# A change to a kernel

A Trainium2 kernel in raw Bass. Each change is traced through the code before it is run; then its result is given, and at the end why.

## The inputs

From the reference program:

~~~python
D_MODEL = 1024
BATCH = 1
SEQ = 256
DEPTH = 2
N_HEADS = 16
HEAD_DIM = D_MODEL // N_HEADS
MOBA_BLOCK = 256
MOBA_TOPK = 3
Q_CHUNK = 32
ROPE_THETA = 10000.0
RWKV_HEAD = 64
RWKV_HEADS = D_MODEL // RWKV_HEAD
DECAY_LORA = 64
AAA_LORA = 64
GATE_LORA = 128
LNX_EPS = 64e-5
D_FF = ((8 * D_MODEL // 3 + 127) // 128) * 128
CONV_WIDTH = 3
N_MIXERS = 2
N_ATTN_LAYERS = (DEPTH + N_MIXERS - 1) // N_MIXERS
N_RWKV_LAYERS = DEPTH // N_MIXERS
RMS_EPS = 1e-6
_first_inputs = first_inputs
_narrow_inputs = first_inputs
CHUNK = 64
Q_BLOCK = 128
MEM_LEN = 256
ROPE_THETA_2 = 500000.0
LN_EPS = 1e-5
DEEPNORM_ALPHA = (2.0 * DEPTH) ** 0.25
DEEPNORM_BETA = (8.0 * DEPTH) ** -0.25
DIFF_HEADS = 8
DIFF_HEAD_DIM = 64
DIFF_ROPE_DIM = DIFF_HEAD_DIM // 4
MLA_HEADS = 8
MLA_Q_RANK = 256
MLA_KV_RANK = 256
MLA_ROPE_DIM = 32
MLA_NOPE_DIM = 96
MLA_V_DIM = 128
IDX_HEADS = 16
IDX_DIM = 64
IDX_ROPE_DIM = IDX_DIM // 4
IDX_TOPK_MAX = 256
MEM_HEADS = 4
N_GROUPS = 4
EXPERTS_PER_GROUP = 4
def setup_inputs(seed=0):
    out = dict(first_inputs(seed))
    for name, value in second_inputs(seed + 1).items():
        if name != "x":
            out[name + "_2"] = value
    return out
def setup_inputs(seed=0):
    import zlib
    import numpy as np
    out = dict(_drawn_inputs(seed))
    spreads = {}
    factors = {'a_lambda_2': 8.0,
     'a_subln_g_2': 8.0,
     'b_q_norm_g_2': 8.0,
     'b_kv_norm_g_2': 8.0,
     'moe_b_group_2': 8.0,
     'moe_b_expert_2': 8.0}
    for name, (base, spread) in spreads.items():
        noise = np.random.default_rng([zlib.crc32(name.encode()), seed]).standard_normal(out[name].shape)
        drawn = base * np.exp(spread * noise) if base else spread * noise
        out[name] = jnp.asarray(drawn.astype(out[name].dtype))
    for name, factor in factors.items():
        out[name] = (out[name] * factor).astype(out[name].dtype)
    return out
~~~

## The kernel

This version passes the check below. Parts that the changes do not touch are left out, as marked.

~~~python
import math
from collections import namedtuple
from contextlib import ExitStack, contextmanager
import numpy as np
import concourse.bass as bass
from concourse import mybir
F32 = mybir.dt.float32
F32R = mybir.dt.float32r
I32 = mybir.dt.int32
ALU = mybir.AluOpType
ACT = mybir.ActivationFunctionType
AX = mybir.AxisListType.X
P = 128
SEQ = 256
D = 1024
T = SEQ // P
KD = D // P
COLS = 512
F_FF = ((8 * D // 3 + 127) // 128) * 128
FT = F_FF // P
FU = FT // 2
N_EXPERTS, N_GROUPS, PER_GROUP, EXPERT_FF = 16, 4, 4, 512
EU = N_EXPERTS * EXPERT_FF // (2 * P)
EPG = 4
SLOTS_E = 64
# ... lines 26 to 42 left out
ROUTE = N_GROUPS + N_EXPERTS
BLK = 2048
# ... lines 45 to 54 left out
Norm = namedtuple("Norm", "kind gain bias src first")
class Signal:
    def __init__(self, sem):
        self.sem, self.base, self.count = sem, 0, 0
    def up(self, step=1, runs=1):
        self.count += step * runs
        return self.sem
    def at(self, n):
        return self.base + n
def build_program(nc, d, out):
    with ExitStack() as ctx:
        def sb(name, shape, dt=F32):
            return ctx.enter_context(nc.sbuf_tensor(name, shape, dt))
        ring = sb("ring", [P, SLOTS, UNIT])
        h = sb("h", [P, T, D])
        xT = sb("xT", [P, KD, SEQ])
# ... lines 71 to 77 left out
        stat = sb("stat", [P, 128])
        overflow = sb("overflow", [P, 1], I32)
# ... lines 80 to 101 left out
        def bank(b):
            return ps[:, b, :]
        def blk(i):
            return span(i, i + 1)
        def fill(pe, n, b=7):
            wide = ident[:].rearrange("p (o f) -> p o f", o=1).broadcast_to([P, 2, P])
            for _ in range(n):
                pe.matmul(bank(b)[:, 0:2 * P].rearrange("p (o f) -> p o f", o=2), ident[:], wide, start=True, stop=True, skip_group_check=True)
# ... lines 110 to 113 left out
        def col(name, i, n=1):
            return cols[:, COL[name] + i:COL[name] + i + n]
        signals = {}
        def sig(name):
            if name not in signals:
                signals[name] = Signal(ctx.enter_context(nc.semaphore(name)))
            return signals[name]
# ... lines 121 to 124 left out
        def link(eng, name, ins, step=1):
# ... lines 126 to 181 left out
        unscaled = []
# ... lines 183 to 186 left out
            link(dve, "dve_step", dve.scalar_tensor_tensor(x, x, scale, product, ALU.mult, ALU.add))
# ... lines 188 to 200 left out
        ms, std, rstd, shift, warm = stat[:, 2:4], stat[:, 4:6], stat[:, 6:8], stat[:, 36:38], stat[:, 38:39]
# ... lines 202 to 217 left out
                link(dve, "dve_step", dve.tensor_tensor(ms, mean, mean, ALU.mult))
# ... lines 219 to 221 left out
        def norm_dve(dve, norm):
            root, inv_ready, ready = sig("row_root"), sig("inverse_ready"), sig("normed_dve")
            mean_squares(dve, norm.kind, norm.first)
            dve.wait_ge(root.sem, root.at(1))
            if norm.kind == "ln":
                link(dve, "dve_step", dve.reciprocal(rstd, std))
                dve.scalar_tensor_tensor(shift, mean, -1.0, rstd, ALU.mult, ALU.mult).then_inc(inv_ready.up(), 1)
            else:
                dve.reciprocal(rstd, std).then_inc(inv_ready.up(), 1)
                dve.wait_ge(inv_ready.sem, inv_ready.at(1))
            for c in row_halves():
                if norm.kind == "ln":
                    ins = dve.tensor_scalar(h[:, 0, c], h[:, 0, c], mean[:, 0:1], rstd[:, 0:1], ALU.subtract, ALU.mult)
                else:
                    ins = dve.tensor_scalar(norm.src[:, 0, c], h[:, 0, c], rstd[:, 0:1], None, ALU.mult)
                ins.then_inc(ready.up(), 1)
        def norm_act(act, norm):
            ms_ready, root, inv_ready, ready = sig("mean_square"), sig("row_root"), sig("inverse_ready"), sig("normed_act")
            act.wait_ge(ms_ready.sem, ms_ready.at(1))
            act.activation(std, ms, ACT.Sqrt).then_inc(root.up(), 1)
            act.wait_ge(inv_ready.sem, inv_ready.at(1))
            for c in row_halves():
                if norm.kind == "ln":
                    ins = act.activation(h[:, 1, c], h[:, 1, c], ACT.Identity, bias=shift[:, 1:2], scale=rstd[:, 1:2])
                else:
                    ins = act.activation(norm.src[:, 1, c], h[:, 1, c], ACT.Copy, scale=rstd[:, 1:2])
                ins.then_inc(ready.up(), 1)
        def norm_pe(pe, norm, place, after):
            ready, tp = [sig("normed_dve"), sig("normed_act")], sig("transposed")
            for f in range(2):
                for t in range(T):
                    pe.wait_ge(ready[t].sem, ready[t].at(f + 1))
                    for k in range(4 * f, 4 * f + 4):
                        ins = pe.transpose(place(k)[:, t * P:(t + 1) * P], norm.src[:, t, k * P:(k + 1) * P], ident[:])
                        if t == T - 1 and k in after:
                            ins.then_inc(tp.up(after[k]), after[k])
# ... lines 258 to 262 left out
        def norm_x_act(act, norm, xs, k):
            tp, made, high, split = sig("transposed"), sig("x_made"), sig("x_high"), sig("x_split")
# ... lines 265 to 276 left out
        def norm_x_dve(dve, norm, xs, k):
            high, split = sig("x_high"), sig("x_split")
# ... lines 279 to 284 left out
        def split_norm(kind, gain, bias=None, z=None, first=False):
# ... lines 286 to 288 left out
        def norm(kind, gain, bias=None, z=None):
            norm = Norm(kind, gain, bias, z if kind == "rms" else h, False)
            def place(k):
                return bank(k // 2)[:, (k % 2) * SEQ:(k % 2 + 1) * SEQ]
            with new_block() as block:
                tp = sig("transposed")
                @block.scalar
                def _(act):
                    norm_act(act, norm)
                    for k in (0, 1, 4, 5):
                        act.wait_ge(tp.sem, tp.at((k | 1) + 1))
                        if bias is None:
                            act.activation(xT[:, k, :], place(k), ACT.Copy, scale=gain[:, k:k + 1])
                        else:
                            act.activation(xT[:, k, :], place(k), ACT.Identity, bias=bias[:, k:k + 1], scale=gain[:, k:k + 1])
                @block.vector
                def _(dve):
                    norm_dve(dve, norm)
                    for k in (2, 3, 6, 7):
                        dve.wait_ge(tp.sem, tp.at((k | 1) + 1))
                        if bias is None:
                            dve.tensor_scalar(xT[:, k, :], place(k), gain[:, k:k + 1], None, ALU.mult)
                        else:
                            dve.tensor_scalar(xT[:, k, :], place(k), gain[:, k:k + 1], bias[:, k:k + 1], ALU.mult, ALU.add)
                @block.tensor
                def _(pe):
                    fill(pe, 3)
                    norm_pe(pe, norm, place, {1: 2, 3: 2, 5: 2, 7: 2})
                    fill(pe, 4)
            if kind != "rms":
                unscaled.append(bias is not None)
        def norm_out(store):
            with new_block() as block:
                ms_ready, root, inv_ready, rows_in, done = sig("mean_square"), sig("row_root"), sig("inverse_ready"), sig("rows_loaded"), sig("rows_done")
# ... lines 323 to 349 left out
        def transpose_all(pairs, scale=None):
            with new_block() as block:
                tp, free = sig("transposed"), [sig("act_evacuated"), sig("dve_evacuated")]
# ... lines 353 to 389 left out
            link(dve, "dve_step", dve.tensor_tensor(b[:, :, half:rot], v[:, :, 0:half], wide(sin[:, half:rot]), ALU.mult))
# ... lines 391 to 401 left out
        def split_operands(bufs, width):
            close_part()
            with ExitStack() as space:
                opened[0] += 1
                yield [[space.enter_context(nc.sbuf_tensor(f"{name}_{x}{opened[0]}", shape, F32R))[:] for x in "hl"]
# ... lines 407 to 410 left out
        def split_projection(block, j0, units, src, xs, ws, act_evac, dve_evac, act_first=None, act_between=None, dve_between=None, norm=None):
            x_high, x_split, high, split, used = (sig(x) for x in ("x_high", "x_split", "weights_high", "weights_split", "chunk_used"))
# ... lines 413 to 576 left out
        def attention(maps, q, k, v, dv, o, scale, masked, work, diff=False):
# ... lines 578 to 646 left out
                                link(dve, "dve_step", dve.tensor_scalar(rs[:, b, :], rs[:, b, :], nlam[:], None, ALU.mult))
# ... lines 648 to 703 left out
            def step(ins):
                link(dve, "dve_step", ins)
# ... lines 706 to 739 left out
        def ffn_stage(n_units, layer, norm, row_src=(), ahead=()):
# ... lines 741 to 744 left out
            with ExitStack() as space:
                def parts_of(name, shape):
                    return [space.enter_context(nc.sbuf_tensor(f"{name}_{x}{layer}", shape, F32R))[:] for x in "hl"]
# ... lines 748 to 753 left out
                number = {x: q for q, x in enumerate(order)}
# ... lines 755 to 762 left out
                with new_block() as block:
                    x_ready, high, split, used = (sig(x) for x in ("x_split", "weights_high", "weights_split", "chunk_used"))
# ... lines 765 to 769 left out
                    def _(pe):
# ... lines 771 to 776 left out
                        for u, c in order:
                            pe.wait_ge(split.sem, split.at(number[u, c] + 1))
                            w = [chunk(part, u, c) for part in range(2)]
                            if c < 4:
                                if c == 0 and u >= 2:
                                    pe.wait_ge(hid_ready.sem, hid_ready.at(u - 1))
                                for k in range(KD):
                                    if number[u, c] == 0:
                                        pe.wait_ge(x_ready.sem, x_ready.at(k + 1))
                                    mm = three(pe, bank(2 * (u % 2) + c // 2)[:, (c % 2) * SEQ:(c % 2 + 1) * SEQ], [x[:, k, :] for x in w], [x[:, k, :] for x in xs],
                                               k == 0, k == KD - 1)
                            elif u < n_units - 1:
                                pe.wait_ge(hid_ready.sem, hid_ready.at(u + 1))
                                for t in range(T):
                                    for n in range(2):
                                        mm = quarter(u, c, t, n)
# ... lines 793 to 796 left out
                        for t in range(T):
                            for n in range(2):
                                for c in (4, 5):
                                    mm = quarter(n_units - 1, c, t, n)
# ... lines 801 to 803 left out
                    def _(act):
# ... lines 805 to 817 left out
                        for u in range(n_units + 1):
# ... lines 819 to 822 left out
                            if u < n_units:
# ... lines 824 to 830 left out
                                for f in range(2):
                                    ft = 2 * u + f
                                    act.activation(conv[:, b, f, :], g[:, f, :], ACT.Identity, bias=col("conv_b", layer * FT + ft),
                                                   scale=col("conv_w", (layer * 3 + 2) * FT + ft)).then_inc(biased.up(), 1)
# ... lines 835 to 901 left out
        def rwkv():
# ... lines 903 to 920 left out
            with new_block() as block:
                mix_ready, mm, evac = sig("mix_ready"), sig("product_ready"), sig("act_evacuated")
# ... lines 923 to 925 left out
                    link(dve, "dve_step", dve.tensor_tensor(xx[:, :, 1:SEQ], xT[:, :, 0:SEQ - 1], xT[:, :, 1:SEQ], ALU.subtract))
                    link(dve, "dve_step", dve.tensor_scalar(xx[:, :, 0:1], xT[:, :, 0:1], -1.0, None, ALU.mult))
# ... lines 928 to 1014 left out
            with new_block() as block:
# ... lines 1016 to 1028 left out
                def _(dve):
                    def step(ins):
                        link(dve, "dve_step", ins)
                    for m in range(KD):
                        dve.tensor_scalar(kk[:, m, :], kx[:, m, :], col("k_k", m), None, ALU.mult).then_inc(kk_raw.up(), 1)
# ... lines 1034 to 1049 left out
                    dve.tensor_tensor(sgm, cum, sgm, ALU.subtract).then_inc(diff_ready.up(), 1)
# ... lines 1051 to 1068 left out
                def _(act):
# ... lines 1070 to 1072 left out
                    act.activation(root, bank(0)[0:HEADS, 0:SEQ], ACT.Sqrt).then_inc(nrm.up(), 1)
                    act.wait_ge(rk_ready.sem, rk_ready.at(1))
                    act.wait_ge(cum_ready.sem, cum_ready.at(1))
                    act.activation(scratch, cum, ACT.Exp, scale=DECAY).then_inc(exp_ready.up(), 1)
                    act.wait_ge(diff_ready.sem, diff_ready.at(1))
                    act.wait_ge(exp_ready.sem, exp_ready.at(1))
                    act.activation(cum, cum, ACT.Exp, scale=-DECAY).then_inc(exp_ready.up(), 1)
                    act.activation(sgm, sgm, ACT.Exp, scale=DECAY).then_inc(exp_ready.up(), 1)
# ... lines 1081 to 1105 left out
            X = [spare[:, 4096 + i * 512:4608 + i * 512].rearrange("p (m s) -> p m s", m=KD) for i in range(2)]
# ... lines 1107 to 1132 left out
            with new_block() as block:
# ... lines 1134 to 1138 left out
                def wait(eng, name, count):
                    eng.wait_ge(n[name].sem, n[name].at(count))
                @block.sync
                def _(sp):
                    sp.dma_start(rows[:, 0, :], d["lnx_w"].rearrange("(o f) -> o f", o=1).broadcast_to([P, D])).then_inc(c_in.up(16), 16)
                    sp.dma_start(rows[:, 1, :], d["lnx_b"].rearrange("(o f) -> o f", o=1).broadcast_to([P, D])).then_inc(c_in.up(16), 16)
# ... lines 1145 to 1251 left out
                def _(act):
# ... lines 1253 to 1270 left out
                    for c in range(NCH):
# ... lines 1272 to 1296 left out
                        act.activation(stat[64:128, 32:48], stat[64:128, 16:32], ACT.Sqrt).then_inc(sig("row_root").up(), 1)
# ... lines 1298 to 1301 left out
                def _(dve):
                    def step(ins):
                        link(dve, "dve_step", ins)
# ... lines 1305 to 1331 left out
                    def gate(c):
                        wait(dve, "z_turned", c + 1)
                        dve.tensor_tensor(xT[:, :, c * CHUNK:(c + 1) * CHUNK], by_pair(bank(M_BANK)), gT[:, :, c * CHUNK:(c + 1) * CHUNK], ALU.mult).then_inc(n["z_gated"].up(), 1)
                    dve.wait_ge(masks_in.sem, masks_in.count)
# ... lines 1336 to 1340 left out
                    for c in range(NCH):
# ... lines 1342 to 1356 left out
                        dve.tensor_tensor(rows3(Y), rows3(Y), by_head(sm), ALU.subtract).then_inc(sig("centred").up(), 1)
# ... lines 1358 to 1363 left out
                        dve.tensor_scalar(stat[64:128, 16:32], sm, 1.0 / HD, LNX_EPS, ALU.mult, ALU.add).then_inc(sig("mean_square").up(), 1)
# ... lines 1365 to 1383 left out
        def ln_cols(i):
            return col("ln_g", i * KD, KD), col("ln_b", i * KD, KD)
# ... lines 1386 to 1389 left out
        def differential():
# ... lines 1391 to 1399 left out
            with new_block() as block:
# ... lines 1401 to 1403 left out
                def _(pe):
                    fill(pe, 14)
                @block.scalar
                def _(act):
                    act.activation(blk(2), blk(5), ACT.Square).then_inc(sq.up(), 1)
                    act.wait_ge(ms.sem, ms.at(1))
                    act.activation(stat[:, 16:32], stat[:, 0:16], ACT.Sqrt).then_inc(root.up(), 1)
                @block.vector
                def _(dve):
                    dve.wait_ge(sq.sem, sq.at(1))
                    link(dve, "dve_step", dve.tensor_reduce(stat[:, 0:16], blk(2).rearrange("p (a f) -> p a f", f=P), AX, ALU.add))
                    dve.tensor_scalar(stat[:, 0:16], stat[:, 0:16], 1.0 / P, LN_EPS, ALU.mult, ALU.add).then_inc(ms.up(), 1)
                    link(dve, "dve_step", dve.tensor_scalar(stat[:, 48:49], col("subln", 0), 1.0 - LAMBDA_INIT, None, ALU.mult))
                    dve.wait_ge(root.sem, root.at(1))
                    link(dve, "dve_step", dve.reciprocal(stat[:, 32:48], stat[:, 16:32]))
                    link(dve, "dve_step", dve.tensor_tensor(o3, o3, stat[:, 32:48].rearrange("p (a o) -> p a o", o=1).broadcast_to([P, 16, P]), ALU.mult))
            transpose_all([(o, xT)], scale=stat[:, 48:49])
            project(2, residual=ALPHA, row_src=(d["ln_g"][0], d["ln_b"][0]))
        def cross_attention(layer):
            project_features(xT, fm(2), norm=split_norm("ln", *ln_cols(3 * layer)))
            o = tok(3)
            attention(4, lambda m, t: [fm(2)[:, 2 * m + i, t * P:(t + 1) * P] for i in range(2)], lambda m: [memK[:, 2 * m + i, :] for i in range(2)],
                      lambda m, kt: memV[:, kt, m * 256:(m + 1) * 256], 256, lambda m, t: o[:, t, m * 256:(m + 1) * 256],
# ... lines 1427 to 1436 stand in the diff
            w = space.enter_context(nc.sbuf_tensor(f"routing{layer}", [P, BLK], F32))[:]
            put, *parts_h = [space.enter_context(nc.sbuf_tensor(f"{x}{layer}", [P, BLK], F32R))[:] for x in ("places", "token_h", "token_l")]
            parts_h = [x.rearrange("p (t f) -> p t f", t=T) for x in parts_h]
            lg, key = w[:, 0:40].rearrange("p (t n) -> p t n", t=T), w[:, 40:48].rearrange("p (t n) -> p t n", t=T)
            gsel, es = w[:, 48:56].rearrange("p (t n) -> p t n", t=T), w[:, 56:64].rearrange("p (t n) -> p t n", t=T)
# ... lines 1442 to 1447 left out
            comb = stat[:, 64:96].rearrange("p (t g e) -> p t g e", t=T, g=4)
            bias, rank = w[:, 192:212], w[:, 212:216]
            sel, place = w[:, 224:256].rearrange("p (t g e) -> p t g e", t=T, g=4), w[:, 256:288]
            tri, ones, slot_no = w[:, 512:512 + P], w[:, 640:640 + P], w[:, 768:768 + SLOTS_E]
            hids = w[:, 1024:1152].rearrange("p (f s) -> p f s", f=2)
            put_w = blk(2)
# ... lines 1454 to 1457 left out
            QUAD = 4 * SLOTS_E
            UQ = EU // N_GROUPS
            QUARTERS = [(t, c) for t in range(T) for c in range(2)]
            rowsE = span(4, 6).rearrange("p (e s) -> p e s", e=N_EXPERTS)
            hid = blk(3)[:, 0:1024].rearrange("p (b f s) -> p b f s", b=2, f=2)
            act_out = blk(3)[:, 1024:2048].rearrange("p (b f s) -> p b f s", b=2, f=2)
# ... lines 1464 to 1469 stand in the diff
                return n // UQ + 1 < N_GROUPS and n % UQ in (1, 2, 5, 6)
            def aside(n):
                return sum(sw_at(m) or gather_at(m) for m in range(n + 1))
# ... lines 1473 to 1482 stand in the diff
                def runs(eng, body):
                    for u in range(EPG):
# ... lines 1485 to 1492 left out
                def at(i, u):
                    return i * EPG + u
                def either(eng, dense, sparse):
                    eng.wait_ge(known.sem, known.at(1))
                    counts = {s: s.count for s in signals.values()}
                    full = eng.value_load(overflow[0:1, 0:1], min_val=0, max_val=1)
                    with eng.If(full == 0):
                        sparse()
                    for s, n in counts.items():
                        s.count = n
                    with eng.Else():
                        dense()
                def scale(dve):
                    unscaled[:] = scale_bias
                    scale_rows(dve)
                    dve.tensor_copy(stat[:, 40:41], stat[:, 36:37]).then_inc(scaled.up(), 1)
                def load_rows(act):
                    act.wait_ge(scaled.sem, scaled.at(1))
                    for n, r in enumerate(row_src):
                        act.dma_start(rows[:, n, :], r.rearrange("(o f) -> o f", o=1).broadcast_to([P, D])).then_inc(rows_in.up(16), 16)
                def gate_up_weights(j):
                    return ring[:, j % SLOTS, 0:DOWN_AT].rearrange("p (g k n) -> p g k n", g=2, k=KD)
                def down_weights(j):
# ... lines 1516 to 1527 stand in the diff
                    n = N_EXPERTS
                    pe.matmul(bank(1)[:, 0:n], tri, s0, start=True, stop=True)
                    for o, a in ((n, tri), (2 * n, ones)):
# ... lines 1531 to 1537 stand in the diff
                            for f in range(2):
                                for k in range(4):
                                    last = pe.transpose(bank(2 * t + f)[:, k * P:(k + 1) * P], h[:, t, (4 * f + k) * P:(4 * f + k + 1) * P], ident[:])
                        last.then_inc(turned.up(), 1)
                        pe.wait_ge(x_made.sem, x_made.at(1))
                        for e in range(N_EXPERTS):
                            if e >= 8 and e % 2 == 0:
                                pe.wait_ge(weights_in.sem, weights_in.at(e // 2 - 3))
                            for t in range(T):
                                c = comb[:, t, e // 4, e % 4:e % 4 + 1].broadcast_to([P, P])
# ... lines 1548 to 1581 left out
                    def sparse():
# ... lines 1583 to 1589 left out
                        def gate_up(n):
# ... lines 1591 to 1594 left out
                            for k in range(KD):
                                if n == 0 and k % 2 == 0:
                                    copied = (x_act, x_dve)[k // 2 % 2]
                                    pe.wait_ge(copied.sem, copied.at(k // 4 + 1))
# ... lines 1599 to 1602 left out
                        def scatter(e, done=None):
                            pe.wait_ge(aside_out.sem, aside_out.at(aside(e // 2 * 4)))
                            pe.wait_ge(y_copied.sem, y_copied.at(e + 1))
                            for t, c in QUARTERS:
# ... lines 1607 to 1609 left out
                                if done is not None:
                                    last.then_inc(done.up(), 1)
                        def down(n):
# ... lines 1613 to 1615 left out
                            for f in range(2):
                                for c in range(2):
                                    last = pe.matmul(bank(2)[c * SLOTS_E:(c + 1) * SLOTS_E, :], hids[:, f, :], wd[:, f, c * 512:(c + 1) * 512],
                                                     start=(n % 2 == 0 and f == 0), stop=(n % 2 == 1 and f == 1), skip_group_check=True)
                            last.then_inc(dn.up(), 1)
                        def work_aside(n):
# ... lines 1622 to 1626 left out
                            if sw_at(n):
                                e0 = 4 * q + u // 2
                                pe.wait_ge(put_weighted.sem, put_weighted.at(1 if q == 0 else 2))
                                for e in (e0, e0 + 1):
                                    for t in range(T):
                                        at = ((e - e0) * T + t) * P
                                        for c in range(2):
# ... lines 1634 to 1640 stand in the diff
                            last.then_inc(aside_done.up(), 1)
                        def turn(n):
                            pe.wait_ge(hid_made.sem, hid_made.at(n + 1))
                            up = slice(SLOTS_E, 2 * SLOTS_E)
# ... lines 1645 to 1651 stand in the diff
                            last = gather(4 + k // 2, 0, k, k % 2)
                            if k % 2:
# ... lines 1654 to 1662 left out
                        down(EU - 1)
                        scatter(N_EXPERTS - 1, summed)
# ... lines 1665 to 1671 stand in the diff
                    act.wait_ge(e_in.sem, e_in.at(2))
                    act.activation(de, dm, ACT.Exp).then_inc(e_out.up(), 1)
                    act.activation(stat[:, 41:42], ident[:, 0:1], ACT.Silu)
                    def dense():
                        act.wait_ge(turned.sem, turned.at(1))
                        for t in range(T):
                            for f in range(2):
                                ins = act.copy(xT[:, 4 * f:4 * f + 4, t * P:(t + 1) * P], bank(2 * t + f).rearrange("p (k s) -> p k s", k=4))
# ... lines 1680 to 1691 left out
                    def sparse():
                        def input_rows(b, q, k, at):
                            return act.activation(xs[q % 2][:, k, :], bank(b)[:, at * QUAD:(at + 1) * QUAD], ACT.Identity, bias=shift[:, k:k + 1], scale=gain[:, k:k + 1])
# ... lines 1695 to 1699 left out
                        for n in range(EU):
                            q, u = n // UQ, n % UQ
                            act.wait_ge(gu.sem, gu.at(n + 1))
                            act.activation(sg[SLOTS_E:2 * SLOTS_E, :], bank(0)[0:SLOTS_E, 0:2 * P], ACT.Silu).then_inc(silu_done.up(), 1)
# ... lines 1704 to 1722 left out
                def _(dve):
                    def step(ins):
                        link(dve, "dve_step", ins)
                    def w4(x):
                        return x.rearrange("p (t o) -> p t o", o=1).broadcast_to([P, T, 4])
                    wr = rank.rearrange("p (o n) -> p o n", o=1).broadcast_to([P, T, 4])
                    def first_max(x, m, onehot):
                        step(dve.tensor_reduce(m, x, AX, ALU.max))
                        step(dve.tensor_tensor(key, x, w4(m), ALU.is_equal))
# ... lines 1732 to 1743 stand in the diff
                        el = lg[:, t, 4:ROUTE].rearrange("p (g e) -> p e g", g=4)
                        ins = dve.tensor_tensor(eg[:, t], el, gsel[:, t:t + 1, :].broadcast_to([P, 4, 4]), ALU.mult)
                    step(ins)
                    step(dve.tensor_reduce(es, eg, AX, ALU.add))
                    first_max(es, m1, oh1)
                    step(dve.scalar_tensor_tensor(es2, oh1, MASKED, es, ALU.mult, ALU.add))
                    first_max(es2, m2, oh2)
                    dve.tensor_tensor(dm, m2, m1, ALU.subtract).then_inc(e_in.up(), 1)
                    step(dve.tensor_tensor(tmp, oh1, oh2, ALU.add))
                    for t in range(T):
# ... lines 1754 to 1759 stand in the diff
                    step(dve.tensor_tensor(den, den, gsum, ALU.mult))
                    step(dve.reciprocal(w1, den))
# ... lines 1762 to 1764 left out
                    step(dve.tensor_tensor(tmp, oh1, oh2, ALU.add))
                    for t in range(T):
# ... lines 1767 to 1783 stand in the diff
                        def body(i, u, r):
                            b = u % 2
                            up = bank(2 * b + 1).rearrange("p (f s) -> p f s", f=2)
# ... lines 1787 to 1790 left out
                            dve.tensor_tensor(act_out[:, b], act_out[:, b], e.broadcast_to([P, 2, SEQ]), ALU.mult).then_inc(weighted.up(1, r), 1)
# ... lines 1792 to 1794 left out
                    def sparse():
                        for m in (1, 3):
                            dve.wait_ge(first_out.sem, first_out.at(m + 1))
# ... lines 1798 to 1804 stand in the diff
                        for n in range(EU):
                            dve.wait_ge(silu_done.sem, silu_done.at(n + 1))
                            dve.tensor_tensor(hid_tok[up, :], sg[up, :], bank(0)[up, 0:2 * P], ALU.mult).then_inc(hid_made.up(), 1)
                            dve.wait_ge(hid_turned.sem, hid_turned.at(n + 1))
                            dve.tensor_copy(hids, bank(1)[:, 0:2 * SLOTS_E].rearrange("p (f s) -> p f s", f=2)).then_inc(hid_ready.up(), 1)
                            if n == 9:
                                scale(dve)
                    either(dve, dense, sparse)
                    for n, (t, c) in enumerate(QUARTERS):
# ... lines 1814 to 1820 left out
                def _(sp):
                    sp.dma_start(bias, d["route_b"][layer].rearrange("(o f) -> o f", o=1).broadcast_to([P, ROUTE])).then_inc(got.up(16), 16)
                    sp.dma_start(w[:, 512:512 + 2 * P + SLOTS_E], d["slots"]).then_inc(got.up(16), 16)
                    sp.dma_start(rank, d["rank"].rearrange("(o f) -> o f", o=1).broadcast_to([P, 4])).then_inc(got.up(16), 16)
# ... lines 1825 to 1839 left out
        def sparse_mla():
# ... lines 1841 to 1847 left out
            with new_block() as block:
                mm, ev, dv = sig("product_ready"), sig("act_evacuated"), sig("dve_evacuated")
                sq, ms, root, ready, tp = sig("row_stats"), sig("mean_square"), sig("row_root"), sig("normed"), sig("transposed")
# ... lines 1851 to 1853 left out
                def _(pe):
                    arrived(pe, j0)
                    w = ring[:, j0 % SLOTS, 0:KD * B_IN].rearrange("p (k n) -> p k n", k=KD)
                    for t in range(T):
                        for c in range(2):
                            for k in range(KD):
                                last = pe.matmul(bank(2 * t + c)[:, 0:B_IN // 2], xT[:, k, t * P:(t + 1) * P], w[:, k, halves[c]:halves[c + 1]], start=(k == 0), stop=(k == KD - 1))
                            last.then_inc(mm.up(), 1)
                    unit_done(j0, mm)
                    for t in range(T):
# ... lines 1864 to 1866 left out
                        last.then_inc(tp.up(), 1)
# ... lines 1868 to 1871 left out
                    last.then_inc(tp.up(), 1)
                @block.scalar
                def _(act):
                    for t in range(T):
                        for c in range(2):
                            act.wait_ge(mm.sem, mm.at(2 * t + c + 1))
# ... lines 1878 to 1883 left out
                    act.activation(stat[:, 8:12], stat[:, 4:8], ACT.Sqrt).then_inc(root.up(), 1)
                    act.wait_ge(tp.sem, tp.at(T + 1))
# ... lines 1886 to 1889 left out
                def _(dve):
                    def step(ins):
                        link(dve, "dve_step", ins)
                    step(dve.memset(kpad, 0.0))
                    dve.wait_ge(sq.sem, sq.at(4))
                    dve.tensor_scalar(stat[:, 4:8], stat[:, 0:4], 1.0 / Q_RANK, LN_EPS, ALU.mult, ALU.add).then_inc(ms.up(), 1)
# ... lines 1896 to 1914 left out
                    for t in range(T):
                        dve.wait_ge(tp.sem, tp.at(t + 1))
# ... lines 1917 to 1921 left out
            with new_block() as block:
                mm, ev = sig("product_ready"), sig("act_evacuated")
                @block.tensor
                def _(pe):
# ... lines 1926 to 1928 left out
                    for a in range(2):
                        for c in range(2):
                            for t in range(T):
# ... lines 1932 to 1935 left out
                                last.then_inc(mm.up(), 1)
# ... lines 1937 to 1941 left out
                    for hd in range(KD):
# ... lines 1943 to 1946 left out
                        if hd % 2:
                            last.then_inc(mm.up(), 1)
                            n += 1
                    for c in range(2):
                        for t in range(T):
# ... lines 1952 to 1954 left out
                            last.then_inc(mm.up(), 1)
# ... lines 1956 to 1959 left out
                def _(act):
                    n = 0
                    for a in (q_tok, qi_tok):
                        for c in range(2):
                            for t in range(T):
                                act.wait_ge(mm.sem, mm.at(n + 1))
                                act.copy(a[:, t, c * 512:(c + 1) * 512], bank(n % 8)).then_inc(ev.up(), 1)
                                n += 1
                    for hd in range(0, KD, 2):
                        act.wait_ge(mm.sem, mm.at(n + 1))
                        act.copy(kT[0:96, hd:hd + 2, :], bank(n % 8)[0:96, :].rearrange("p (a s) -> p a s", a=2)).then_inc(ev.up(), 1)
                        n += 1
                    for c in range(2):
                        for t in range(T):
                            act.wait_ge(mm.sem, mm.at(n + 1))
# ... lines 1975 to 1990 left out
            with new_block() as block:
                mm, ev, summed = sig("product_ready"), sig("act_evacuated"), [sig("early_scores_summed"), sig("late_scores_summed")]
# ... lines 1993 to 1995 left out
                def _(pe):
                    for i in range(IDX_HEADS):
# ... lines 1998 to 2002 left out
                        last.then_inc(mm.up(), 1)
                    fill(pe, 24)
                @block.scalar
                def _(act):
                    for i in range(IDX_HEADS):
                        act.wait_ge(mm.sem, mm.at(i + 1))
# ... lines 2009 to 2011 left out
                        act.activation(relus[:, i % 4, 0:P + SEQ], bank(i % 4)[:, 0:P + SEQ], ACT.Relu).then_inc(ev.up(), 1)
                @block.vector
                def _(dve):
# ... lines 2015 to 2028 left out
                    for _ in range(TOPK // 8):
                        for t, (lo, hi) in enumerate(SUM):
                            dve.max(top8[:, t, :], left[:, lo:hi]).then_inc(found[t].up(), 1)
                        for t, (lo, hi) in enumerate(SUM):
                            dve.wait_ge(found[t].sem, found[t].count)
                            dve.match_replace(left[:, lo:hi], top8[:, t, :], left[:, lo:hi], TAKEN).then_inc(found[t].up(), 1)
                        for t in range(T):
                            dve.wait_ge(found[t].sem, found[t].count)
# ... lines 2037 to 2084 left out
    before, upto = (s_ < t_).astype(f), (s_ <= t_).astype(f)
# ... lines 2086 to 2133 left out
~~~

## The check

Each version is built for the chip and then run in the instruction-level simulator with its race detector on. The run must end, and the outputs must be finite and agree with the reference within bounds. A version can fail by a data race, a semaphore race, a deadlock, NaN or inf, wrong values, a read of memory that it has not written, or a refusal by the build. The simulator fills memory that was never written with NaN and refuses most reads of bytes that still belong to an earlier tile.

## Change 1, to the kernel above

~~~diff
--- before.py
+++ after.py
@@ -1427,10 +1427,10 @@
                       256 ** -0.5, False, (blk(4), blk(5)))
             transpose_all([(o, xT)])
             project(2, residual=ALPHA, row_src=(d["ln_g"][3 * layer + 1], d["ln_b"][3 * layer + 1]))
-            norm("ln", *ln_cols(3 * layer + 1))
         def mixture(layer, gain, shift, store=None):
             row_src = (d["ln_g"][3 * layer + 2], d["ln_b"][3 * layer + 2])
-            scale_bias, unscaled[:] = list(unscaled), []
+            scale_bias, unscaled[:] = list(unscaled) + [True], []
+            own_norm = Norm("ln", gain, shift, h, False)
             close_part()
             space = ExitStack()
             opened[0] += 1
@@ -1464,6 +1464,8 @@
             j0 = next_unit(EU)
             moe_i = moe_at.index(j0)
             steps = EU // EPG
+            def turned_rows(k):
+                return bank(k // 2)[:, (k % 2) * SEQ:(k % 2 + 1) * SEQ]
             def sw_at(n):
                 return n % UQ in (0, 4)
             def gather_at(n):
@@ -1473,10 +1475,11 @@
             with new_block() as block:
                 got, mm, e_in, e_out = sig("small_loaded"), sig("product_ready"), sig("max_ready"), sig("exps_ready")
                 chosen, placed, known, high = sig("experts_chosen"), sig("tokens_placed"), sig("overflow_known"), sig("tokens_high")
-                low = sig("tokens_low")
+                low, from_act, from_dve = sig("tokens_low"), sig("x_from_act"), sig("x_from_dve")
                 gu, dn, summed, scaled, rows_in = sig("gate_up_done"), sig("down_done"), sig("experts_summed"), sig("rows_scaled"), sig("rows_loaded")
                 turned, x_made, weights_out, weights_in, act_ready, weighted, dense_hid = (sig(f"{x}{layer}") for x in (
                     "rows_turned", "input_made", "weight_rows_ready", "weight_rows_copied", "dense_gate_active", "gate_weighted", "dense_hidden"))
+                placed_late = sig(f"late_placed{layer}")
                 first_out, x_act, x_dve, put_weighted, aside_done, aside_out, silu_done, hid_made, hid_turned, hid_ready, y_copied = (sig(f"{x}{layer}") for x in (
                     "first_gathered", "first_copied_act", "first_copied_dve", "places_weighted", "aside_done", "aside_copied", "silu_done",
                     "expert_hidden_made", "hidden_turned", "hidden_copied", "outputs_copied"))
@@ -1516,12 +1519,16 @@
                     return ring[:, j % SLOTS, DOWN_AT:UNIT].rearrange("p (f n) -> p f n", f=2)
                 @block.tensor
                 def _(pe):
-                    for t in range(T):
-                        for k in range(KD):
-                            last = pe.matmul(bank(0)[:, t * ROUTE:(t + 1) * ROUTE], xT[:, k, t * P:(t + 1) * P], col("route", (layer * KD + k) * ROUTE, ROUTE),
-                                             start=(k == 0), stop=(k == KD - 1))
+                    fill(pe, 3)
+                    norm_pe(pe, own_norm, turned_rows, {1: 2, 3: 2, 5: 2, 7: 2})
+                    for n, (k, copied, count) in enumerate([(0, from_act, 1), (2, from_dve, 1), (1, from_act, 2), (3, from_dve, 2),
+                                                            (4, from_act, 3), (6, from_dve, 3), (5, from_act, 4), (7, from_dve, 4)]):
+                        pe.wait_ge(copied.sem, copied.at(count))
+                        for t in range(T):
+                            last = pe.matmul(bank(4)[:, t * ROUTE:(t + 1) * ROUTE], xT[:, k, t * P:(t + 1) * P], col("route", (layer * KD + k) * ROUTE, ROUTE),
+                                             start=(n == 0 and t == 0), stop=(n == KD - 1), skip_group_check=True)
                     last.then_inc(mm.up(), 1)
-                    fill(pe, 6)
+                    fill(pe, 11)
                     pe.wait_ge(got.sem, got.at(48))
                     pe.wait_ge(chosen.sem, chosen.at(1))
                     s0, s1 = [sel[:, t].rearrange("p g e -> p (g e)") for t in range(T)]
@@ -1531,7 +1538,7 @@
                         pe.matmul(bank(1)[:, o:o + n], a, s1, start=True, stop=False)
                         last = pe.matmul(bank(1)[:, o:o + n], ones, s0, start=False, stop=True)
                     last.then_inc(mm.up(), 1)
-                    fill(pe, 1)
+                    fill(pe, 4)
                     def dense():
                         pe.wait_ge(scaled.sem, scaled.at(1))
                         for t in range(T):
@@ -1634,7 +1641,7 @@
                                             last = pe.matmul(bank(3)[c * SLOTS_E:(c + 1) * SLOTS_E, at:at + P], put_w[:, t * D + e * SLOTS_E:t * D + (e + 1) * SLOTS_E], ident[:],
                                                              start=True, stop=True, skip_group_check=True)
                             else:
-                                pe.wait_ge(placed.sem, placed.at(2))
+                                pe.wait_ge(placed_late.sem, placed_late.at(1))
                                 k0 = {1: 0, 2: 2, 5: 4, 6: 6}[u]
                                 for k in (k0, k0 + 1):
                                     last = gather(3, q + 1, k, k - k0)
@@ -1645,7 +1652,6 @@
                             for f in range(2):
                                 last = pe.transpose(bank(1)[:, f * SLOTS_E:(f + 1) * SLOTS_E], hid_tok[up, f * P:(f + 1) * P], ident[up, up])
                             last.then_inc(hid_turned.up(), 1)
-                        fill(pe, 2)
                         pe.wait_ge(low.sem, low.at(T))
                         pe.wait_ge(placed.sem, placed.at(1))
                         for k in range(KD):
@@ -1665,7 +1671,13 @@
                     either(pe, dense, sparse)
                 @block.scalar
                 def _(act):
+                    norm_act(act, own_norm)
+                    tp, halves_in = sig("transposed"), [sig("normed_dve"), sig("normed_act")]
+                    for k in (0, 1, 4, 5):
+                        act.wait_ge(tp.sem, tp.at((k | 1) + 1))
+                        act.activation(xT[:, k, :], turned_rows(k), ACT.Identity, bias=shift[:, k:k + 1], scale=gain[:, k:k + 1]).then_inc(from_act.up(), 1)
                     for t in range(T):
+                        act.wait_ge(halves_in[t].sem, halves_in[t].at(2))
                         act.copy(parts_h[0][:, t, :], h[:, t, :]).then_inc(high.up(), 1)
                     act.wait_ge(e_in.sem, e_in.at(1))
                     act.activation(gexp, gexp, ACT.Exp).then_inc(e_out.up(), 1)
@@ -1732,12 +1744,14 @@
                         step(dve.tensor_tensor(key, key, wr, ALU.mult))
                         step(dve.tensor_reduce(kmx, key, AX, ALU.max))
                         step(dve.tensor_tensor(onehot, key, w4(kmx), ALU.is_equal))
-                    for t in range(T):
-                        dve.wait_ge(high.sem, high.at(t + 1))
-                        dve.tensor_tensor(parts_h[1][:, t, :], h[:, t, :], parts_h[0][:, t, :].bitcast(F32), ALU.subtract).then_inc(low.up(), 1)
+                    norm_dve(dve, own_norm)
+                    tp = sig("transposed")
+                    for k in (2, 3, 6, 7):
+                        dve.wait_ge(tp.sem, tp.at((k | 1) + 1))
+                        dve.tensor_scalar(xT[:, k, :], turned_rows(k), gain[:, k:k + 1], shift[:, k:k + 1], ALU.mult, ALU.add).then_inc(from_dve.up(), 1)
                     dve.wait_ge(mm.sem, mm.at(1))
                     dve.wait_ge(got.sem, got.at(48))
-                    step(dve.tensor_tensor(lg, bank(0)[:, 0:T * ROUTE].rearrange("p (t n) -> p t n", t=T), bias.rearrange("p (o n) -> p o n", o=1).broadcast_to([P, T, ROUTE]), ALU.add))
+                    step(dve.tensor_tensor(lg, bank(4)[:, 0:T * ROUTE].rearrange("p (t n) -> p t n", t=T), bias.rearrange("p (o n) -> p o n", o=1).broadcast_to([P, T, ROUTE]), ALU.add))
                     first_max(lg[:, :, 0:4], gmx, gsel)
                     dve.tensor_tensor(gexp, lg[:, :, 0:4], w4(gmx), ALU.subtract).then_inc(e_in.up(), 1)
                     for t in range(T):
@@ -1754,6 +1768,21 @@
                         g = gsel[:, t, :].rearrange("p (g o) -> p g o", o=1).broadcast_to([P, 4, 4])
                         ins = dve.tensor_tensor(sel[:, t], tmp[:, t:t + 1, :].broadcast_to([P, 4, 4]), g, ALU.mult)
                     ins.then_inc(chosen.up(), 1)
+                    for t in range(T):
+                        dve.wait_ge(high.sem, high.at(t + 1))
+                        dve.tensor_tensor(parts_h[1][:, t, :], h[:, t, :], parts_h[0][:, t, :].bitcast(F32), ALU.subtract).then_inc(low.up(), 1)
+                    dve.wait_ge(mm.sem, mm.at(2))
+                    step(dve.tensor_reduce(stat[:, 0:1], bank(1)[:, T * N_EXPERTS:(T + 1) * N_EXPERTS], AX, ALU.max))
+                    dve.tensor_scalar(overflow[:], stat[:, 0:1], float(SLOTS_E), None, ALU.is_gt).then_inc(known.up(), 1)
+                    step(dve.scalar_tensor_tensor(place, bank(1)[:, 0:T * N_EXPERTS], 1.0, w[:, 224:256], ALU.add, ALU.mult))
+                    put4, put_w4 = [x.rearrange("p (t e s) -> p t e s", t=T, e=N_EXPERTS) for x in (put, put_w)]
+                    def by_expert(x, es):
+                        return x.rearrange("p (t e o) -> p t e o", t=T, o=1)[:, :, es, :].broadcast_to([P, T, es.stop - es.start, SLOTS_E])
+                    EARLY, LATE = slice(0, 4), slice(4, N_EXPERTS)
+                    def put_places(es_, done):
+                        number = slot_no.rearrange("p (a b s) -> p a b s", a=1, b=1).broadcast_to([P, T, es_.stop - es_.start, SLOTS_E])
+                        dve.tensor_tensor(put4[:, :, es_, :], by_expert(place, es_), number, ALU.is_equal).then_inc(done.up(), 1)
+                    put_places(EARLY, placed)
                     dve.wait_ge(e_out.sem, e_out.at(2))
                     step(dve.tensor_reduce(gsum, gexp, AX, ALU.add))
                     step(dve.tensor_scalar(den, de, 1.0, None, ALU.add))
@@ -1767,17 +1796,6 @@
                         g = gsel[:, t, :].rearrange("p (g o) -> p g o", o=1).broadcast_to([P, 4, 4])
                         ins = dve.tensor_tensor(comb[:, t], tmp[:, t:t + 1, :].broadcast_to([P, 4, 4]), g, ALU.mult)
                     step(ins)
-                    dve.wait_ge(mm.sem, mm.at(2))
-                    step(dve.tensor_reduce(stat[:, 0:1], bank(1)[:, T * N_EXPERTS:(T + 1) * N_EXPERTS], AX, ALU.max))
-                    dve.tensor_scalar(overflow[:], stat[:, 0:1], float(SLOTS_E), None, ALU.is_gt).then_inc(known.up(), 1)
-                    step(dve.scalar_tensor_tensor(place, bank(1)[:, 0:T * N_EXPERTS], 1.0, w[:, 224:256], ALU.add, ALU.mult))
-                    put4, put_w4 = [x.rearrange("p (t e s) -> p t e s", t=T, e=N_EXPERTS) for x in (put, put_w)]
-                    def by_expert(x, es):
-                        return x.rearrange("p (t e o) -> p t e o", t=T, o=1)[:, :, es, :].broadcast_to([P, T, es.stop - es.start, SLOTS_E])
-                    EARLY, LATE = slice(0, 4), slice(4, N_EXPERTS)
-                    for es_ in (EARLY, LATE):
-                        number = slot_no.rearrange("p (a b s) -> p a b s", a=1, b=1).broadcast_to([P, T, es_.stop - es_.start, SLOTS_E])
-                        dve.tensor_tensor(put4[:, :, es_, :], by_expert(place, es_), number, ALU.is_equal).then_inc(placed.up(), 1)
                     def dense():
                         scale(dve)
                         dve.wait_ge(weights_in.sem, weights_in.at(PAIRS))
@@ -1798,7 +1816,9 @@
                             for k in (2 * m, 2 * m + 1):
                                 ins = dve.tensor_scalar(xs[0][:, k, :], bank(4 + m)[:, (k % 2) * QUAD:(k % 2 + 1) * QUAD], gain[:, k:k + 1], shift[:, k:k + 1], ALU.mult, ALU.add)
                             ins.then_inc(x_dve.up(), 1)
-                        dve.wait_ge(placed.sem, placed.at(2))
+                            if m == 1:
+                                put_places(LATE, placed_late)
+                        dve.wait_ge(placed_late.sem, placed_late.at(1))
                         for es_ in (EARLY, LATE):
                             dve.tensor_tensor(put_w4[:, :, es_, :], put4[:, :, es_, :].bitcast(F32), by_expert(stat[:, 64:96], es_), ALU.mult).then_inc(put_weighted.up(), 1)
                         up = slice(SLOTS_E, 2 * SLOTS_E)
~~~

### Trace

1. Hunks in order.
   - (a) `cross_attention` loses `norm("ln", *ln_cols(3 * layer + 1))`. `mixture` adds `True` to `scale_bias` and builds `own_norm`.
   - (b) `turned_rows(k)`: banks 0-3, two 256-column halves each.
   - (c) New semaphores `x_from_act`, `x_from_dve`, `late_placed{layer}`.
   - (d) PE: `fill` on bank 7, `norm_pe`, then router logits in bank 4 instead of bank 0, with one `start`.
   - (e) `fill` counts change.
   - (f) The late gather waits on `placed_late`.
   - (g) ACT: `norm_act`, four `xT` writes, waits on `halves_in`.
   - (h) DVE: `norm_dve`, four `xT` writes, logits read from bank 4.
   - (i) DVE: the `low` subtraction, overflow and `place` move ahead of `comb`, and `put_places(EARLY)` raises `placed`.
   - (j) The old block is removed; LATE moves into `sparse` after `m == 1`.

2. Hunk (a): does `unscaled` stay the same? The old `norm` with kind "ln" and a bias appended `True`, after which `mixture` took `list(unscaled)`. The new code takes the list and adds `[True]`, giving an identical list. `Norm("ln", gain, shift, h, False)` matches the old tuple, because `z if kind == "rms" else h` gave `h`. The parameter `shift` shadows the stat slice only inside `mixture`; `norm_dve` and `norm_act` close over `stat[:, 36:38]`. The body of `mean_squares` is left out; its call has the same arguments as before.

3. Transposes. `norm_pe` runs f=0, t=0, k=0..3, then t=1, k=0..3, then f=1. `after = {1: 2, 3: 2, 5: 2, 7: 2}` fires only at t=1, so `transposed` reaches 2, 4, 6, 8 after k=1, 3, 5, 7. The readers wait `(k | 1) + 1`: ACT k=0,1 wait 2, k=4,5 wait 6; DVE k=2,3 wait 4, k=6,7 wait 8. At value 2, bank 0 is complete and PE is writing bank 1. At 4, bank 1 is complete and PE is in bank 2. No reader shares a bank with a PE write. The Trainium skill's PSUM page makes that bank rule the one to check, and it holds here.

4. Router loop. ACT raises `x_from_act` in the order 0, 1, 4, 5, so counts 1-4 mean those k. DVE raises `x_from_dve` in the order 2, 3, 6, 7. The PE list (0, act 1), (2, dve 1), (1, act 2), (3, dve 2), (4, act 3), (6, dve 3), (5, act 4), (7, dve 4) agrees item by item. Every `xT` slice is written before its read.

5. Accumulation in bank 4: columns 0:20 for t=0 and 20:40 for t=1 are interleaved. `start=(n == 0 and t == 0)` clears the bits of the whole bank; t=1 at n=0 finds clear bits and overwrites; n=1..7 add. The PSUM page of the Trainium skill names this idiom, `first_mm` only on the first matmul with disjoint columns. A `start` on t=1 at n=0 would have cleared the bits of t=0, so that n=1 overwrites instead of adding; it is absent. DVE reads after `mm.at(1)`, raised by the last matmul; matmuls complete in program order. This is correct.

6. Could bank 4 be overwritten before DVE reads `lg`? The next printed PE writes to banks 4-7 are `gather(4 + k // 2, ...)` after `low.at(T)` and `placed.at(1)`, both raised by DVE after `chosen`, which depends on `lg`. `fill` touches bank 7 only. That order holds.

7. Bank 1 again. The place matmuls write it after all eight `copied` waits and `chosen`, so the DVE reads of k=2,3 are over. DVE reads the counts after `mm.at(2)`. `known` is raised before the `place` read of bank 1: can PE enter a branch and overwrite it? In `sparse`, PE waits `placed.at(1)`, raised after the `step` that made `place`; `turn` waits `hid_made`. In `dense`, PE waits `scaled.at(1)`, later still on DVE. Both paths are ordered.

8. ACT and `h`. `norm_dve` writes `h[:, 0]` in two halves and raises `normed_dve` twice; `norm_act` does so for `h[:, 1]`. The `parts_h[0]` copies wait `halves_in[t].at(2)`, the full count, so the t=1 copy is guarded against ACT's own earlier writes. DVE's subtraction waits `high.at(t + 1)`, which covers its own h write through ACT. PE's transposes of `h` end before `mm` 1, ahead of any later scaling of `h`.

9. Stat and aliases. `stat[:, 0:1]` is overwritten by the overflow maximum; `norm_dve`'s statistic reads precede `normed_dve` 2, and DVE has passed `high` by then. `place` and `sel` are both `w[:, 224:256]`: PE's reads of `s0`, `s1` finish before `mm` 2, which DVE awaits before writing `place`. The later `comb` lines use `tmp` and `gsel`, not `sel`. LATE therefore still finds `place` intact in the printed code.

10. Does raising `known` before `comb` expose `comb`? The `dense` PE read waits `scaled` and then `x_made`; DVE reaches `scale(dve)` only after `step(ins)` of `comb`. In `sparse`, `comb` feeds `put_weighted` on DVE itself, after that same `step`. Nothing in the printed ACT code reads it.

11. LATE. DVE in `sparse`: m=1 waits `first_out` 2, copies, raises `x_dve`, writes LATE and raises `placed_late`; m=3 waits `first_out` 4; then it waits `placed_late.at(1)` and weights both parts. The EARLY bytes of `put` are also covered, since `first_out` follows PE's `placed` wait. PE's n=1 gather waits `placed_late.at(1)`; the first gathers use q=0, experts 0-3, which are EARLY. Does PE need LATE to raise `first_out` 4? The printed initial gathers wait only `low` and `placed`, so no cycle forms.

12. `either` saves and restores counts. `placed_late` exists before it, so the sparse increment is undone for the dense trace, and its name is per layer, so a dense run leaves no missing count for the next layer. `placed` and `known` are raised outside the branches. Other waits on `placed` in the lines left out cannot be examined.

13. Cycles: ACT raises `high` before waiting `e_in`; DVE raises `e_in` 1 and 2 before waiting `high`, and the `high` copies do not need `e_in`. PE's second `mm` needs `chosen`, raised before DVE waits `mm` 2. All chains progress. No buffer is added, only four more semaphores. DVE operands from PSUM are one tensor each (`turned_rows`, bank 4, bank 1), which is legal.

14. The riskiest access is the early `known` with bank 1 still to be read and LATE unwritten; `pe.wait_ge(placed.sem, placed.at(1))` and `placed_late.at(1)` close it. The remaining doubt is in lines left out, chiefly `mean_squares` scratch and other uses of shared signals. The forecast is a pass.

Verdict before the run: it passes the check (chance of passing: 87 in 100).

### Result

The version passed the check. It also gave the right result on a Trainium2 chip.

## Why change 1 passed

A near version failed with a data race:

~~~text
RaceCondition: Single-core race (core 0)
READ(places1) without proper synchronization with prior op WRITE(places1) which is DVE instruction #1761, but this READ is only synchronized with DVE instructions through #1759.
Prior Instruction I-19313 : DVE TensorTensor wait:S[dve_step]>=319 out=[dt.float32r@places1_set:[[2048, 128], [1024, 2], [1, 256]]] in=[dt.float32@routing1_set+256:[[2048, 128], [16, 2], [1, 4], [0, 64]], dt.float32@routing1_set+768:[[2048, 128], [0, 2], [0, 4], [1, 64]]] op=AluOpType.is_equal  update:S[tokens_placed]++1
[cut]
~~~

From that version to this one:

~~~diff
--- before.py
+++ after.py
@@ -1480,4 +1480,5 @@
                 turned, x_made, weights_out, weights_in, act_ready, weighted, dense_hid = (sig(f"{x}{layer}") for x in (
                     "rows_turned", "input_made", "weight_rows_ready", "weight_rows_copied", "dense_gate_active", "gate_weighted", "dense_hidden"))
+                placed_late = sig(f"late_placed{layer}")
                 first_out, x_act, x_dve, put_weighted, aside_done, aside_out, silu_done, hid_made, hid_turned, hid_ready, y_copied = (sig(f"{x}{layer}") for x in (
                     "first_gathered", "first_copied_act", "first_copied_dve", "places_weighted", "aside_done", "aside_copied", "silu_done",
@@ -1641,5 +1642,5 @@
                                                              start=True, stop=True, skip_group_check=True)
                             else:
-                                pe.wait_ge(placed.sem, placed.at(2))
+                                pe.wait_ge(placed_late.sem, placed_late.at(1))
                                 k0 = {1: 0, 2: 2, 5: 4, 6: 6}[u]
                                 for k in (k0, k0 + 1):
@@ -1779,8 +1780,8 @@
                         return x.rearrange("p (t e o) -> p t e o", t=T, o=1)[:, :, es, :].broadcast_to([P, T, es.stop - es.start, SLOTS_E])
                     EARLY, LATE = slice(0, 4), slice(4, N_EXPERTS)
-                    def put_places(es_):
+                    def put_places(es_, done):
                         number = slot_no.rearrange("p (a b s) -> p a b s", a=1, b=1).broadcast_to([P, T, es_.stop - es_.start, SLOTS_E])
-                        dve.tensor_tensor(put4[:, :, es_, :], by_expert(place, es_), number, ALU.is_equal).then_inc(placed.up(), 1)
-                    put_places(EARLY)
+                        dve.tensor_tensor(put4[:, :, es_, :], by_expert(place, es_), number, ALU.is_equal).then_inc(done.up(), 1)
+                    put_places(EARLY, placed)
                     dve.wait_ge(e_out.sem, e_out.at(2))
                     step(dve.tensor_reduce(gsum, gexp, AX, ALU.add))
@@ -1817,6 +1818,6 @@
                             ins.then_inc(x_dve.up(), 1)
                             if m == 1:
-                                put_places(LATE)
-                        dve.wait_ge(placed.sem, placed.at(2))
+                                put_places(LATE, placed_late)
+                        dve.wait_ge(placed_late.sem, placed_late.at(1))
                         for es_ in (EARLY, LATE):
                             dve.tensor_tensor(put_w4[:, :, es_, :], put4[:, :, es_, :].bitcast(F32), by_expert(stat[:, 64:96], es_), ALU.mult).then_inc(put_weighted.up(), 1)
~~~

The delicate place is LATE, moved into `sparse`. `either` records every count, traces `sparse`, restores them with `s.count = n`, then traces `dense`. An increment made only in `sparse` therefore happens at run time but is missing from the count kept afterwards. `sig(f"late_placed{layer}")` makes this harmless: each layer's late signal is separate and never reused by a later layer.

The near version raised `placed` for LATE. `sig("tokens_placed")` has no layer in its name. In layer 0 a sparse run raised it twice (EARLY, LATE), while the kept count was 1. If the next block's base is that count (the lines setting `base` are left out), layer 1's `placed.at(1)` asks for 2, already reached, so it passes before layer 1's EARLY write.

The message fits. The write is to `places1`, updates `tokens_placed`, and has 2 by 256 elements, which is four experts of 64 slots, so EARLY. The read is ordered only through #1759, not #1761. The part of the message shown does not name the reader; it is likely a PE gather after `pe.wait_ge(placed.sem, placed.at(1))`. The rule, that a branch's increments must match the count kept where later code, such as the next layer, reuses that semaphore, comes from the code of `either`.

The trace in hindsight. The forecast was right. Step 12 decided it, through "its name is per layer", but the risk was pinned to the wrong branch: "a dense run leaves no missing count" holds even with a shared signal, since the kept count is the dense one. It is a sparse run that leaves a surplus of 1. Step 14 ranked early `known` and unwritten LATE as riskiest, not this. Recounted, steps 3, 4, 5, 11 and 13 hold: `transposed` 2, 4, 6, 8; eight `copied` waits; 40 logit columns; four new semaphores over two layers. Step 9 misread one line: `sel` is `w[:, 224:256]` but `place` is `w[:, 256:288]`, as the message's input `routing1_set+256` also shows, so the two do not share bytes and `place` stays intact without that argument. Step 1 (i) also misplaced the `low` subtraction: it was already ahead of `comb` and moves later, to after `chosen`. Steps 2 and 9 rested on the unseen `mean_squares`, and step 12 on unseen `base` lines. The pass settles those doubts for the tested inputs; a layer taking `dense` is not shown by any run here.

To carry over. When an increment moves into one arm of a runtime branch whose bookkeeping keeps the other arm's count, compare both arms' totals per semaphore and check whether a later layer reuses that semaphore by name.
